# A change to a kernel

A Trainium2 kernel in raw Bass. Each change is traced through the code before it is run; then its result is given, and at the end why.

## The inputs

From the reference program:

~~~python
D_MODEL = 2048
BATCH = 1
SEQ = 256
DEPTH = 2
CHUNK = 64
EPS = 1e-6
D_MIX = D_MODEL
D_LRU = D_MIX // 2
LRU_BLOCKS = 16
LRU_BLOCK = D_LRU // LRU_BLOCKS
CONV_WIDTH = 4
LRU_C = 8.0
HEAD_DIM = 64
N_Q_HEADS = (D_MIX - D_LRU) // HEAD_DIM
N_KV_HEADS = 2
Q_PER_KV = N_Q_HEADS // N_KV_HEADS
Q_DIM = N_Q_HEADS * HEAD_DIM
KV_DIM = N_KV_HEADS * HEAD_DIM
IN_COLS = 2 * D_LRU + Q_DIM + 2 * KV_DIM
WINDOW = 128
WINDOW_CHUNKS = WINDOW // CHUNK
S5_GROUP = 16
S5_GROUPS = D_MODEL // S5_GROUP
S5_STATE = 64
D_FF = 4 * D_MODEL
N_EVEN = (DEPTH + 1) // 2
N_ODD = DEPTH // 2
NEG_INF = -1e30
kernel_name = "hybrid_rglru_swa_sink_s5_trunk"
~~~

The reference program's inputs, by name, type and shape:

~~~text
x: float32 [1, 256, 2048]
mix_norm_e: float32 [1, 2048]
w_in_e: float32 [1, 2048, 3328]
conv_w: float32 [1, 4, 1024]
conv_b: float32 [1, 1024]
lru_wa: float32 [1, 16, 64, 64]
lru_ba: float32 [1, 1024]
lru_wx: float32 [1, 16, 64, 64]
lru_bx: float32 [1, 1024]
lru_lambda: float32 [1, 1024]
q_gain: float32 [1, 64]
k_gain: float32 [1, 64]
sinks: float32 [1, 16]
w_out_e: float32 [1, 2048, 2048]
mix_norm_o: float32 [1, 2048]
s5_lam_re: float32 [1, 128, 64]
s5_lam_im: float32 [1, 128, 64]
s5_log_step: float32 [1, 128]
s5_b_re: float32 [1, 128, 64, 16]
s5_b_im: float32 [1, 128, 64, 16]
s5_c_re: float32 [1, 128, 16, 64]
s5_c_im: float32 [1, 128, 16, 64]
s5_d: float32 [1, 2048]
w_glu: float32 [1, 2048, 4096]
ffn_norm: float32 [2, 2048]
w_up: float32 [2, 2048, 8192]
w_down: float32 [2, 8192, 2048]
~~~

## The kernel

This version passes the check below. Parts that the changes do not touch are left out, as marked.

~~~python
from contextlib import ExitStack, contextmanager
import math
import concourse.bass as bass
from concourse import mybir
F32 = mybir.dt.float32
F32R = mybir.dt.float32r
ACT = mybir.ActivationFunctionType
ALU = mybir.AluOpType
AX = mybir.AxisListType
P = 128
D = 2048
L = 256
KC = D // P
# ... lines 14 to 28 left out
NT = 64
TPC = 4
SH = 16
CT = 4
NC4 = L // CT
# ... lines 34 to 45 left out
P_GT = P_XB + 4
P_OUT = P_GT + 4
P_MLP0 = P_OUT + 8
# ... lines 49 to 53 left out
G_MIX0, G_MIX1, G_FF0, G_FF1, C_D, C_CW, C_CB = 0, 16, 32, 48, 64, 80, 112
# ... lines 55 to 58 left out
class Tally:
# ... lines 60 to 70 left out
    def wait(self, eng, n=1):
        self.skip(n)
        eng.wait_ge(self.sem, self.value)
# ... lines 74 to 87 left out
def trunk_kernel(nc, x, mix_norm_e, w_in_e, conv_w, conv_b, lru_wa, lru_ba, lru_wx, lru_bx, lru_lambda,
                 q_gain, k_gain, sinks, w_out_e, mix_norm_o, s5_lam_re, s5_lam_im, s5_log_step,
                 s5_b_re, s5_b_im, s5_c_re, s5_c_im, s5_d, w_glu, ffn_norm, w_up, w_down, out):
    w_in, w_out, w_gl = w_in_e[0], w_out_e[0], w_glu[0]
    ctx = ExitStack()
    with ctx:
# ... lines 94 to 100 left out
        xT = sb("xT", [P, KC, L])
# ... lines 102 to 118 left out
        with ExitStack() as o:
            bc = sb("bc", [P, 2, 2, KC * HD], on=o)
            lamp = sb("lamp", [P, 2, NT, CT], on=o)
            ep = sb("ep", [P, 2, NT, CT], on=o)
            t4 = sb("t4", [P, 4, TPC, SH, CT], on=o)
            bp = sb("bp", [P, 2, 2, TPC, SH, CT], on=o)
            stg = sb("stg", [P, 2, S_ALL], on=o)
            kx = sb("kx", [P, KC, TPC * SH], on=o)
            kd1 = sb("kd1", [P, 2, TPC, SH], on=o)
        with ExitStack() as o:
# ... lines 129 to 135 left out
            uc = sb("uc", [P, 2, 2, CT, NC4], on=o)
# ... lines 137 to 154 left out
        cross = sb("cross", [P, 2, 2, L])
# ... lines 156 to 161 left out
        with ExitStack() as o:
            cti = sb("cti", [P, 2, TPC, HD + 2 * SH], on=o)
# ... lines 164 to 178 left out
        dcol = sb("dcol", [P, NT])
        idm = sb("idm", [P, SH])
        comb = sb("comb", [P, P + CT])
# ... lines 182 to 195 left out
        bc_loaded = sem("bc_loaded")
# ... lines 197 to 208 left out
        unit_done = sem("unit_done")
        crossed = sem("crossed")
        pair_read = sem("pair_read")
# ... lines 212 to 216 left out
        x_final = sem("x_final")
        squared = sem("squared")
        rms_sum = sem("rms_sum")
# ... lines 220 to 261 left out
        d_loaded = sem("d_loaded")
# ... lines 263 to 282 left out
        s5_y = sem("s5_y")
        s5_ge = sem("s5_ge")
        s5_hi = sem("s5_hi")
        zeroed = sem("zeroed")
        out_t = sem("out_t")
        out_c = sem("out_c")
        block = ctx.enter_context(nc.Block())
        braw = bc[:, 0].rearrange("p k (j h) -> p k j h", h=SH)
        craw = bc[:, 1].rearrange("p k (c n) -> p k c n", c=KC)
        kshift = bc.rearrange("p w k (c n) -> p (w k) c n", c=KC)
        kdir = stg.rearrange("p b (c n) -> p (b c) n", n=TPC * HD)
        identg = ident.rearrange("p (t g h) -> p g t h", t=TPC, g=2)
        W = [s5w[:, k, :] for k in range(20)]
        step, a, hb, tmp, s2, c2, ac, ea, th = W[:9]
        lre, lim = lcol[:, 0, :], lcol[:, 1, :]
        em1, mask, t1, t2_, sinb, cosb, X, Y = W[9:17]
        cr, ci, n2 = coef[:, 0, :], coef[:, 1, :], W[19]
        S = [ls[:, k, :] for k in range(6)]
        def steps_of(c):
            return slice(TPC * c, TPC * c + TPC)
        def win_bank():
            return px[:, 0:2, 0:4 * (HD + SH)].rearrange("p b (t n) -> p b t n", t=2)
        def ct_bank():
            return px[:, 2, 0:2 * HD].rearrange("p (k n) -> p k n", k=2)
        def ct_of(c, k):
            return cti[:, c % 2, :, k * (HD + SH):k * (HD + SH) + SH]
        def v_bank():
            return px[:, 0, :].rearrange("p (t k n) -> p t k n", t=TPC, k=2)
        def y_bank():
            return px[:, 2, 0:L].rearrange("p (t n) -> p t n", t=TPC)
        def rho_bank():
            return px[:, 1, :].rearrange("p (t k n) -> p t k n", t=TPC, k=2)
        def g_bank():
            return px[:, 3, :].rearrange("p (t k n) -> p t k n", t=TPC, k=2)
        def glu_unit(u):
            s, h = divmod(u, 2)
            return s, (P_GLU + h) % 2
        def slot_of(c):
            return slot[:, c % NSLOT, :] if c % NSLOT < NSLOT - 1 else slot_last[:, :]
        def cos_of(c):
            return slot_of(c)[:, S_COS:S_SIN].rearrange("p (t n) -> p t n", t=TPC).unsqueeze(2)\
                .to_broadcast([P, TPC, 2, NC4])
        def sin_of(c):
            return slot_of(c)[:, S_SIN:S_ALL].rearrange("p (t k n) -> p t k n", t=TPC, k=2)
        root18 = pb[0:NH, 0].rearrange("p n q -> p (n q)")[:, 0:L]
        def out_unit(u):
            return (u // 2, 2 + u % 2) if u < 8 else (u % 4, (u - 8) // 4)
        def out_banks(p):
            b = 2 * ((P_OUT + p) % 2)
            return ps[:, b:b + 2, :] if p < 2 else px[:, 2 * (p - 2):2 * (p - 2) + 2, :]
        def squares_of(j, c):
            return pt[:, j % 2].rearrange("p n q -> p (n q)")[:, c * L:c * L + L]
        def wide_root(half):
# ... lines 336 to 341 stand in the diff
            return 4 + 41 * c // 15
        def gain(col):
            return pcol[:, bass.ds(col, 1)]
        def double_pairs(eng, n_pairs, body, *per_pair, first=0, last=0):
            for j in range(first):
                body(j, j % 2)
            mid = (n_pairs - first - last) // 2
            if mid:
                with trips(eng, mid, *per_pair) as i:
                    body(i * 2 + first, 0)
                    body(i * 2 + (first + 1), 1)
            for j in range(n_pairs - last, n_pairs):
                body(j, j % 2)
        @block.sync
        def _(sp):
            def load_pair(g, wide, row0, col0, turn=0):
                for s in range(NU):
                    if not (isinstance(g, int) and g == 0):
                        sp.wait_ge(lo_split, (g - 1) * NU + (s + 1))
                    src = wide[bass.ds(row0 + (s + turn) % NU * UK * P, UK * P), bass.ds(col0, TW)]
                    sp.dma_start(raw[:, s], src.rearrange("(c p) n -> p c n", p=P)).then_inc(landed[s], 16)
            def load_mlp(g0, layer, quarters=QTR):
                with sp.Fori(0, quarters) as q:
                    with sp.Fori(0, 8) as j:
                        load_pair(q * 16 + j + g0, w_up[layer], 0, q * D + j * TW)
                    with sp.Fori(0, 8) as j:
                        load_pair(q * 16 + j + (g0 + 8), w_down[layer], q * D, j * TW)
            def load_x(b):
                sp.dma_start(xin[:, :, bass.ts(b, 512)], x[0].rearrange("(a p) d -> p a d", p=P)[:, :, bass.ts(b, 512)])\
                    .then_inc(x_loaded[b], 16)
            def load_first(u):
                s, h = divmod(u, 2)
                if u >= NU:
                    sp.wait_ge(lo_split, u - NU + 1)
                src = w_in[s * UK * P:(s + 1) * UK * P, QKV0 + h * TW:QKV0 + (h + 1) * TW]
                sp.dma_start(raw[:, u % NU], src.rearrange("(c p) n -> p c n", p=P)).then_inc(landed[u % NU], 16)
            load_x(0)
            load_first(0)
            load_x(1)
            load_first(1)
            load_first(2)
            load_x(2)
            load_first(3)
            load_x(3)
            for u in range(NU, 2 * NU):
                load_first(u)
            load_pair(P_Q + 2, w_in, 0, 2 * TW + QKV0)
            sp.wait_ge(zeroed, 1)
            for k, w in enumerate((lru_wa, lru_wx)):
                for h in range(2):
                    half = slice(64 * h, 64 * h + 64)
                    sp.dma_start(wax[half, k, :, half],
# ... lines 394 to 397 left out
            for u in range(4 * NU):
                p, s = out_unit(u)
                sp.wait_ge(lo_split, P_OUT * NU + u - NU + 1)
                src = w_out[s * UK * P:(s + 1) * UK * P, p * TW:(p + 1) * TW]
                sp.dma_start(raw[:, u % NU], src.rearrange("(c p) n -> p c n", p=P)).then_inc(landed[u % NU], 16)
            for j in range(4, 8):
                load_pair(P_OUT + j, w_out, 0, j * TW)
# ... lines 405 to 431 left out
            for c in range(KC):
                sp.wait_ge(s5_ge, c + 1)
                sp.dma_start(y_d[c].rearrange("(t q) (j n) -> (q j) t n", t=TPC, j=CT), yb[:, c % 2])\
# ... lines 435 to 457 left out
        def _(pe):
# ... lines 459 to 491 left out
            def pair(g, d, A, ready=None, base=0, per_unit=0, turn=0, beside=None, freed=None):
                b = 2 * d
                if freed is not None:
                    pe.wait_ge(pair_read, freed)
                elif not (isinstance(g, int) and g < 2):
                    pe.wait_ge(pair_read, g - 1)
                for s in range(NU):
                    pe.wait_ge(lo_split, g * NU + (s + 1))
                    if ready is not None:
                        pe.wait_ge(ready, base + per_unit * (s + 1))
                    for t in range(2):
                        for c in range(UK):
                            n = s * UK + c
                            k = (n + turn * UK) % KC
                            cols = slice(t * P, t * P + P)
                            wide = lambda: mm(ps[:, b + t, :], Wh[:, s, c, cols], A[:, k, :],
                                              start=(n == 0), stop=(n == KC - 1))
                            half = lambda: mm(ps[:, b + t, 0:L], Wl[:, s, c, cols], A[:, k, 0:L],
                                              start=False, stop=False)
                            if n == KC - 1:
                                half()
                                last = wide()
                            else:
                                wide()
                                last = half()
                    last.then_inc(unit_done, 1)
                    if beside:
                        beside(s)
            def channel_sum(n):
                pe.wait_ge(squared, 8 * n - (n > 3))
                mm(sum_bank(n), ones[:, :], ss[:, 0], start=True, stop=False)
                mm(sum_bank(n), ones[:, :], ss[:, 1], start=False, stop=True).then_inc(rms_sum, 1)
            def phase(g0, n, A, **ready):
                def body(j, d):
                    pair(j + g0, (g0 + d) % 2, A, **ready)
                double_pairs(pe, n, body)
# ... lines 528 to 559 left out
            last.then_inc(rms_sum, 1)
# ... lines 561 to 567 left out
            pair(2, 0, A1)
            head_sums(0)
            head_sums(1)
            for g in range(3, P_XB):
                pair(g, g % 2, A1)
# ... lines 573 to 648 left out
            for g in range(P_XB, P_OUT):
                pair(g, g % 2, A1, beside=lambda s: beside((g - P_XB) * NU + s))
            for u in range(4 * NU):
                p, s = out_unit(u)
                if u == 0:
                    pe.wait_ge(pair_read, P_OUT - 1)
                if u == 2:
                    pe.wait_ge(pair_read, P_OUT)
# ... lines 657 to 660 left out
                pe.wait_ge(lo_split, P_OUT * NU + u + 1)
# ... lines 662 to 677 left out
            for j in range(4):
                pair(P_OUT + 4 + j, (P_OUT + j) % 2, A2, freed=P_OUT + 1 + j if j < 2 else None)
            def s5_c_columns(c):
                if c == 0:
                    pe.wait_ge(bc_loaded, 64)
                if c >= 1:
                    pe.wait_ge(ct_ready, c)
                for k in range(2):
                    for g in range(2):
                        last = mm(ct_bank()[64 * g:64 * g + 64, k, :], craw[:, k, c, :], identg[:, g], start=True, stop=True)
                last.then_inc(ct_mm, 1)
            def s5_rows_and_kernels(c):
# ... lines 690 to 696 left out
                for t in range(TPC):
                    for k in range(2):
                        for g in range(2):
                            own = slice(64 * g, 64 * g + 64)
                            n = k * (HD + SH)
                            last = mm(win_bank()[own, t // 2, t % 2, n:n + HD + SH],
                                      bp[own, c % 2, k, t].rearrange("p h j -> p (h j)"),
                                      cti[own, c % 2, t, k * SH:k * SH + HD + SH], start=True, stop=True)
# ... lines 705 to 711 left out
            def mlp(g0, a1_at, a1_unit, a2_at, norm, last_hook=None, hook=None):
                def up(j, d, q=0, quarter0=True):
                    pair(q * 16 + j + g0, (g0 + d) % 2, A1, a1_ready, a1_at, a1_unit)
                    if quarter0 and isinstance(j, int) and j == 0:
                        channel_sum(norm)
                def down(j, d, q=0):
                    pair(q * 16 + j + (g0 + 8), (g0 + d) % 2, A2, a2_ready, q * 8 + a2_at, 2)
# ... lines 719 to 726 left out
                else:
                    double_pairs(pe, 8, up, first=2)
                    double_pairs(pe, 8, down)
                    with pe.Fori(1, QTR - 1) as q:
                        double_pairs(pe, 8, lambda j, d: up(j, d, q, False))
                        double_pairs(pe, 8, lambda j, d: down(j, d, q))
                double_pairs(pe, 8, lambda j, d: up(j, d, QTR - 1, False))
# ... lines 734 to 737 left out
                double_pairs(pe, 8, last_down, last=2 if last_hook else 0)
# ... lines 739 to 768 left out
            def position_sum(squares, first, last):
                for k in range(2):
                    for j in range(CT):
                        done = mm(sum_bank(3)[:, 0:NC4], comb[:, (CT - j) % CT:(CT - j) % CT + P], squares[:, k, j::CT],
                                  start=first and (k, j) == (0, 0), stop=last and (k, j) == (1, CT - 1))
# ... lines 774 to 777 left out
            position_sum(cross[:, (P_GLU - 1) % 2], False, True).then_inc(rms_sum, 1)
# ... lines 779 to 815 left out
            def frames_major(i):
                pe.wait_ge(x_final, 73 + i)
                if i >= 2:
                    pe.wait_ge(out_c, i - 1)
                for a in range(2):
                    for c in range(2):
                        last = nc.tensor.transpose(px[:, i % 2, (2 * a + c) * P:(2 * a + c + 1) * P],
                                                   xT[:, 2 * i + c, a * P:a * P + P], ident[:, :])
# ... lines 824 to 830 left out
        def _(act):
            fn = nc.scalar.activation
            act.dma_start(prow[0:KC, :], mix_norm_e[0].rearrange("(c p) -> c p", p=P)).then_inc(gain_loaded, 16)
            hi = Tally(op_hi)
            xf = Tally(x_final)
# ... lines 836 to 848 left out
            def pair(g, d, nxt=True, before=None, beside=None, late=0):
                if nxt:
                    for s in range(NU - late):
                        split(g + 1, s)
                        if beside:
                            beside(s)
                if before:
                    before()
                act.wait_ge(unit_done, (g + 1) * NU)
                cross_terms(d)
                for s in range(NU - late, NU):
                    split(g + 1, s)
            def rms():
                act.preload_act_table(ACT.Sqrt)
                var.wait(act)
                root.inc(fn(rs[:, :], nv[:, :], ACT.Sqrt))
            def operand_from_x(j, col):
                xf.wait(act)
                for c in range(2):
                    last = fn(A1[:, bass.ds(j * 2 + c, 1), 0:L], xT[:, bass.ds(j * 2 + c, 1), :], ACT.Copy,
                              scale=gain(j * 2 + (col + c)))
                hi.inc(last)
            act.wait_ge(gain_ready, 1)
            for i in range(KC // 2):
                act.wait_ge(xt_done, i + 1)
                src = px[:, i % 3, :].rearrange("p (c t) -> p c t", c=2)
                fn(xT[:, 2 * i:2 * i + 2, :], src, ACT.Copy).then_inc(x_copied, 1)
                for c in range(2):
                    last = fn(A1[:, 2 * i + c, 0:L], src[:, c], ACT.Copy, scale=gain(G_MIX0 + 2 * i + c))
                hi.inc(last)
# ... lines 879 to 896 left out
            pair(2, 0)
# ... lines 898 to 903 left out
            pair(3, 1)
            pair(4, 0)
# ... lines 906 to 921 left out
            def attended(i):
# ... lines 923 to 925 left out
                hi.inc(fn(A2[:, LC + i, 0:L], px[:, 3, 0:L], ACT.Copy))
# ... lines 927 to 936 left out
                    act.wait_ge(qk_var, 1)
                    fn(root18[:, :], nv[0:NH, :], ACT.Sqrt).then_inc(qk_root, 1)
                if n == SLOT_Q:
                    act.wait_ge(kd_ready, 1)
                    act.dma_start(kd[64:P, 0, :], kvT[0:64, 0, :]).then_inc(kd_loaded, 16)
                    act.dma_start(kd[0:64, 1, :], kvT[64:P, 0, :]).then_inc(kd_loaded, 16)
                i, odd = divmod(n - ATT0, 2)
                if odd and 0 <= i < LC:
                    softmax_exp(i)
                if not odd and 0 <= i - 2 < LC:
                    copy_probs(i - 2)
                if odd and 0 <= i - 2 < LC:
                    attended(i - 2)
                if 0 <= n - GATE0 < LC:
                    if n == GATE0:
                        act.wait_ge(lru_sp, 1)
                    else:
                        gate_tanh(n - GATE0 - 1)
                    gates(n - GATE0)
                if n == GATE0 + LC:
                    gate_tanh(LC - 1)
                if n == GATE0 + LC + 1:
                    for c in range(LC):
                        fn(lr[:, c], lr[:, c], ACT.Exp, scale=ls[:, 5, c:c + 1]).then_inc(lru_a, 1)
            for g in range(P_XB, P_OUT):
                pair(g, g % 2, beside=lambda s: beside((g - P_XB) * NU + s))
            def out_split(u):
                split(P_OUT + u // NU, u % NU)
            def decay_root(h):
                act.wait_ge(lru_m2, h + 1)
                fn(lt[:, 4 * h:4 * h + 4], lt[:, 4 * h:4 * h + 4], ACT.Sqrt).then_inc(lru_m, 1)
            def lru_high(h):
                act.wait_ge(lru_u, LC)
                for c in range(4 * h, 4 * h + 4):
                    act.wait_ge(lru_y, c + 1)
                    hi.inc(fn(A2[:, c, 0:L], gT[:, c], ACT.Copy))
            out_split(4)
            decay_root(0)
            out_split(5)
            decay_root(1)
            out_split(6)
            act.wait_ge(g_ready, 4)
            for c in range(0, LC, 4):
                fn(gT[:, c:c + 4], gT[:, c:c + 4], ACT.Gelu_apprx_tanh).then_inc(lru_h, 1)
            out_split(7)
            lru_high(0)
            out_split(8)
            out_split(9)
            out_split(10)
            lru_high(1)
            for u in range(11, 16):
                out_split(u)
            for p in range(4):
# ... lines 990 to 1002 stand in the diff
                    fn(xin.rearrange("p a (i d) -> p a i d", i=8)[:, :, i, :],
                       px[:, i % 2, :].rearrange("p (a d) -> p a d", a=2), ACT.Copy).then_inc(out_c, 1)
            def mlp(g0, final, hook=None, last_hook=None):
                def up(j, d, q=0, quarter0=True, beside=None):
                    pair(q * 16 + j + g0, (g0 + d) % 2, beside=beside,
                         before=rms if quarter0 and isinstance(j, int) and j == 0 else None)
                    hid.wait(act)
                    c = (g0 + d) % 2
                    hi.inc(fn(A2[:, bass.ds(j * 2, 2), 0:L], cross[:, c], ACT.Copy))
                def down(j, d, q=0, nxt=True, beside=None, late=0):
                    pair(q * 16 + j + (g0 + 8), (g0 + d) % 2, nxt=nxt, beside=beside, late=late)
                if hook:
                    for q in range(QTR - 1):
                        for j in range(8):
                            up(j, j % 2, q, q == 0, beside=lambda s: hook(q * 16 + j, s))
                        for j in range(8):
                            down(j, j % 2, q, beside=lambda s: hook(q * 16 + 8 + j, s))
                else:
                    double_pairs(act, 8, up, (hi, 2), (hid, 2), first=2)
                    double_pairs(act, 8, down)
                    with trips(act, QTR - 2, (hi, 8), (hid, 8)) as q:
                        double_pairs(act, 8, lambda j, d: up(j, d, q + 1, False), (hi, 2), (hid, 2))
                        double_pairs(act, 8, lambda j, d: down(j, d, q + 1))
                double_pairs(act, 8, lambda j, d: up(j, d, QTR - 1, False), (hi, 2), (hid, 2))
                xf.skip(8 * (QTR - 1))
                if not final:
                    for j in range(8):
                        down(j, j % 2, QTR - 1, beside=lambda s: last_hook(j, s), late=1 if j == 7 else 0)
                    last_hook(8, 2)
                else:
                    def last_down(j, d):
                        if isinstance(j, int):
                            store_frames(j)
                        down(j, d, QTR - 1, nxt=not (isinstance(j, int) and j == 7))
                    double_pairs(act, 8, last_down, last=2)
                    store_frames(8)
            def s5_c_columns(c):
                act.wait_ge(ct_mm, c + 1)
                if c >= 2:
                    act.wait_ge(wout_ready, c - 1)
                    act.wait_ge(k_mm, c - 1)
                for k, sign in enumerate((1.0, -1.0)):
                    last = fn(ct_of(c, k), ct_bank()[:, k].rearrange("p (t h) -> p t h", t=TPC), ACT.Copy, scale=sign)
                last.then_inc(ct_ready, 1)
            def s5_b_rows(c):
                act.wait_ge(k_mm, c + 1)
                if c >= 2:
                    act.wait_ge(stg_stored[c % 2], 16 * (c // 2))
                fn(stg[:, c % 2, S_IN:S_OUT].rearrange("p (b t n) -> p b t n", b=2, t=2),
                   win_bank()[:, :, :, SH:SH + 2 * HD], ACT.Copy).then_inc(win_ready, 1)
            def prepare(n, s):
                for c in range(KC):
# ... lines 1055 to 1058 left out
            def scaled_input(j, s):
                if j >= 1 and s == 2:
                    i, b = j - 1, (j - 1) % 2
                    xf.wait(act)
# ... lines 1063 to 1066 left out
                    for k in range(2):
                        last = fn(uc[:, b, k], xT[:, 2 * i + k, :].rearrange("p (n j) -> p j n", j=CT), ACT.Copy,
# ... lines 1069 to 1091 left out
            var.wait(act)
# ... lines 1093 to 1108 left out
            def glu_gate(j, c):
                act.wait_ge(pair_read, j + (P_GLU + 1))
                gate.inc(fn(cross[:, c], cross[:, c], ACT.Sigmoid))
                xf.wait(act)
                for k in range(2):
                    last = fn(A1[:, bass.ds(j + (k - 1), 1), 0:L], xT[:, bass.ds(j + (k - 1), 1), :], ACT.Copy,
                              scale=gain(j + (G_FF1 + k - 1)))
                hi.inc(last)
            def glu(j, d):
                c = (P_GLU + d) % 2
                pair(j + P_GLU, c)
# ... lines 1120 to 1130 left out
            with trips(act, 7, (hi, 1), (xf, 1), (gate, 1)) as i:
# ... lines 1132 to 1135 left out
        def _(dve):
            tt, ts, stt = nc.vector.tensor_tensor, nc.vector.tensor_scalar, nc.vector.scalar_tensor_tensor
            seq = Tally(dve_seq)
            hi = Tally(op_hi)
            sums = Tally(rms_sum)
# ... lines 1141 to 1148 left out
            def parameters():
# ... lines 1150 to 1156 left out
                link(nc.vector.tensor_reduce(idm[:, :], ident.rearrange("p (g h j) -> p j h g", g=2, j=CT)[:, CT - 1], AX.X,
# ... lines 1158 to 1163 left out
            for i in range(KC // 2):
                hi.wait(dve)
# ... lines 1166 to 1184 left out
            def rms():
                sums.wait(dve)
                ts(nv[:, :], sum_bank(sums.value), 1.0 / D, EPS, ALU.mult, ALU.add).then_inc(rms_var, 1)
                root.wait(dve)
                inv_root(nv[:, :], rs[:, :], nw[:, :])
            rs2 = rs[:, :].unsqueeze(1).to_broadcast([P, 2, L])
            def pair(g, d, nxt=True, before=None, beside=None, dest=None, late=0):
                if nxt:
                    for s in range(NU - late):
                        split(g + 1, s)
                        if beside:
                            beside(s)
                if before:
                    before()
                evict(g, d, dest)
# ... lines 1200 to 1204 left out
            def projection(g, d, dest, **kw):
                pair(g, d, **kw)
                link(tt(dest, cross[:, d], rs2, ALU.mult))
            def residual(j, d):
                xs = xT[:, bass.ds(j * 2, 2), :]
                tt(xs, xs, cross[:, d], ALU.add).then_inc(x_final, 1)
            def operand_from_x(j, col):
                hi.wait(dve)
                for c in range(2):
                    k = bass.ds(j + c, 1)
                    last = stt(A1[:, k, L:2 * L], xT[:, k, :], gain(j + (col + c)), A1[:, k, 0:L].bitcast(F32),
                               ALU.mult, ALU.subtract)
                last.then_inc(a1_ready, 1)
# ... lines 1218 to 1292 left out
            def attended(i):
                hi.wait(dve)
# ... lines 1295 to 1334 left out
            for g in range(P_XB, P_OUT):
                j = g - P_XB
                dest = xb[:, 2 * j:2 * j + 2, 3:3 + L] if j < 4 else gT[:, 2 * j - 8:2 * j - 6, :]
                if g < P_OUT - 1:
                    pair(g, g % 2, beside=lambda s: beside(j * NU + s))
                    tt(dest, cross[:, g % 2], rs2, ALU.mult).then_inc(xb_ready if j < 4 else g_ready, 1)
            for s in range(NU):
                split(P_OUT, s)
                beside(7 * NU + s)
            def out_split(u):
                split(P_OUT + u // NU, u % NU)
            def last_gate():
                g = P_OUT - 1
                evict(g, g % 2)
                tt(gT[:, LC - 2:LC, :], cross[:, g % 2], rs2, ALU.mult).then_inc(g_ready, 1)
            def decay_gain(h):
                c = slice(4 * h, 4 * h + 4)
                dve.wait_ge(lru_sq, h + 1)
                stt(lt[:, c], la[:, c], 1.0, lt[:, c], ALU.add, ALU.mult).then_inc(lru_m2, 1)
            def lru_input(h):
                c = slice(4 * h, 4 * h + 4)
                dve.wait_ge(lru_m, h + 1)
                dve.wait_ge(lru_u, 4 * h + 4)
                link(tt(li[:, c], li[:, c], lt[:, c], ALU.mult))
            def lru_scan(h):
                for k in range(4 * h, 4 * h + 4):
                    last = nc.vector.tensor_tensor_scan(la[:, k], lr[:, k], li[:, k], 0.0, ALU.mult, ALU.add)
                link(last)
            def lru_gated(h):
                dve.wait_ge(lru_h, h + 1)
                for k in range(4 * h, 4 * h + 4):
                    tt(gT[:, k], gT[:, k], la[:, k], ALU.mult).then_inc(lru_y, 1)
            def lru_low(h):
                for c in range(4 * h, 4 * h + 4):
                    hi.wait(dve)
                    tt(A2[:, c, L:2 * L], gT[:, c], A2[:, c, 0:L].bitcast(F32), ALU.subtract).then_inc(a2_ready, 1)
            last_gate()
            decay_gain(0)
            out_split(4)
            decay_gain(1)
            out_split(5)
            lru_input(0)
            out_split(6)
            lru_scan(0)
            out_split(7)
            lru_gated(0)
            lru_low(0)
            out_split(8)
            lru_input(1)
            out_split(9)
            lru_scan(1)
            out_split(10)
            lru_gated(1)
            lru_low(1)
            for u in range(11, 16):
                out_split(u)
            for p in range(4):
                out_split(16 + p)
# ... lines 1393 to 1407 stand in the diff
                    pair(q * 16 + j + g0, c, beside=beside,
                         before=rms if quarter0 and isinstance(j, int) and j == 0 else None)
                    link(tt(cross[:, c], cross[:, c], rs2, ALU.mult))
                    stt(cross[:, c], cross[:, c], 0.0, cross[:, c], ALU.max, ALU.mult).then_inc(hid_ready, 1)
                    hi.wait(dve)
                    k = bass.ds(j * 2, 2)
                    tt(A2[:, k, L:2 * L], cross[:, c], A2[:, k, 0:L].bitcast(F32), ALU.subtract).then_inc(a2_ready, 1)
                def down(j, d, q=0, nxt=True, beside=None, late=0):
                    c = (g0 + d) % 2
                    pair(q * 16 + j + (g0 + 8), c, nxt=nxt, beside=beside, late=late)
                    residual(j, c)
                    if late:
                        dve.wait_ge(x_final, 8 * QTR + 8)
                        xs = xT[:, 2 * j:2 * j + 2, :]
                        tt(cross[:, c], xs, xs, ALU.mult).then_inc(last_squares, 1)
                        split(q * 16 + j + (g0 + 9), NU - 1)
                if hook:
                    for q in range(QTR - 1):
                        for j in range(8):
                            up(j, j % 2, q, q == 0, beside=lambda s: hook(q * 16 + j, s))
                        for j in range(8):
                            down(j, j % 2, q, beside=lambda s: hook(q * 16 + 8 + j, s))
                else:
                    double_pairs(dve, 8, up, (hi, 2), (seq, 2), first=2)
                    double_pairs(dve, 8, down)
                    with trips(dve, QTR - 2, (hi, 8), (seq, 8)) as q:
                        double_pairs(dve, 8, lambda j, d: up(j, d, q + 1, False), (hi, 2), (seq, 2))
                        double_pairs(dve, 8, lambda j, d: down(j, d, q + 1))
                double_pairs(dve, 8, lambda j, d: up(j, d, QTR - 1, False), (hi, 2), (seq, 2))
                double_pairs(dve, 8, lambda j, d: down(j, d, QTR - 1, nxt=not (final and isinstance(j, int) and j == 7),
                                                       late=1 if not final and isinstance(j, int) and j == 7 else 0), last=2)
            def prepare(n, s):
                for c in range(KC):
                    if n == prepared_at(c) + 2 and s == 2:
                        dve.wait_ge(win_ready, c + 1)
                        dve.wait_ge(kd1_ready, c + 1)
                        to = kx[:, c].rearrange("p (b t h) -> p b t h", b=2, t=2)
                        diagonal = kd1[:, c % 2].rearrange("p (b t) h -> p b t h", b=2)
                        link(tt(to, win_bank()[:, :, :, 0:SH], diagonal, ALU.add))
                        tt(to, win_bank()[:, :, :, SH + 2 * HD:2 * SH + 2 * HD], to, ALU.add).then_inc(kx_ready, 1)
            mlp(P_MLP0, False, prepare)
            sums.wait(dve)
            ts(nv[:, 0:NC4], sum_bank(3)[:, 0:NC4], 1.0 / D, EPS, ALU.mult, ALU.add).then_inc(rms_var, 1)
            root.wait(dve)
            inv_root(nv[:, 0:NC4], rss[:, :], nw[:, 0:NC4], done=rss_ready)
            def s5_rotate(c):
                dve.wait_ge(s5_v, c + 1)
                if c >= 2:
                    dve.wait_ge(s5_z, c - 1)
                tt(ab[:, c % 2, 0], v_bank(), cos_of(c), ALU.mult)
                tt(ab[:, c % 2, 1], v_bank(), sin_of(c), ALU.mult).then_inc(s5_rot, 1)
            def s5_scan(c):
# ... lines 1460 to 1479 left out
            def glu_gate(j, c):
                gate.wait(dve)
                link(tt(cross[:, c], cross[:, c], cross[:, 1 - c], ALU.mult))
                xs = xT[:, bass.ds(j - 1, 2), :].rearrange("p c (n i) -> p c i n", i=CT)
                tt(xs, xs, cross[:, c].rearrange("p c (i n) -> p c i n", i=CT), ALU.add).then_inc(x_final, 1)
                operand_from_x(j - 1, G_FF1)
            def glu(j, d):
                c = (P_GLU + d) % 2
                pair(j + P_GLU, c)
# ... lines 1489 to 1497 left out
            with trips(dve, 7, (hi, 1), (seq, 1), (gate, 1)) as i:
# ... lines 1499 to 1502 left out
        def _(pool):
            tt = nc.gpsimd.tensor_tensor
            seq = Tally(pool_seq)
            xf = Tally(x_final)
# ... lines 1507 to 1512 left out
            link(nc.gpsimd.memset(comb[:, 0::CT], 1.0))
# ... lines 1514 to 1524 left out
            rows(G_FF0, ffn_norm[0], KC)
            rows(G_FF1, ffn_norm[1], KC)
            rows(C_D, s5_d[0], KC)
# ... lines 1528 to 1546 left out
            def zero_squares():
                link(nc.gpsimd.memset(ss[:, :, :], 0.0))
            sqd = Tally(squared, 8)
            def add_squares(xs):
                sqd.again(pool)
                link(tt(sq[:, :, :], xs, xs, ALU.mult))
                sqd.inc(tt(ss[:, :, :], ss[:, :, :], sq[:, :, :], ALU.add))
# ... lines 1554 to 1594 left out
                link(tt(X, X, t1, ALU.subtract))
                mul(Y, rho[:, :], sinb)
                mul(cr, X, lre)
                mul(t1, Y, lim)
                link(tt(cr, cr, t1, ALU.add))
                pool.wait_ge(s5_inverse, 2)
                mul(cr, cr, n2)
                mul(ci, Y, lre)
                mul(t1, X, lim)
                link(tt(ci, ci, t1, ALU.subtract))
                tt(ci, ci, n2, ALU.mult).then_inc(s5_small, 1)
                pool.wait_ge(s5_small, 1)
            def softplus():
                pool.wait_ge(s5_inverse, 3)
                mul(S[2], S[1], S[2])
                mul(S[3], S[2], S[2])
                ts(S[4], S[3], 1.0 / 15, ALU.mult)
                ts(S[4], S[4], 1.0 / 13, ALU.add)
                for k in (11, 9, 7, 5, 3, 1):
                    mul(S[4], S[4], S[3])
                    ts(S[4], S[4], 1.0 / k, ALU.add)
                mul(S[4], S[4], S[2])
                ts(S[5], pcol2[:, C_LAM:C_LAM + LC], -1.0, ALU.mult)
                ts(S[5], S[5], 0.0, ALU.max)
                ts(S[4], S[4], 2.0, ALU.mult)
                link(tt(S[4], S[4], S[5], ALU.add))
                ts(S[4], S[4], LRU_C, ALU.mult)
                nc.gpsimd.tensor_scalar(S[5], S[4], -1.0, None, ALU.mult).then_inc(lru_sp, 1)
            s5_coefficients()
            softplus()
            for j in range(4):
                c = slice(2 * j, 2 * j + 2)
                pool.wait_ge(xb_ready, j + 1)
                def column(k):
                    return pcol[:, k + 2 * j:k + 2 * j + 2].unsqueeze(2).to_broadcast([P, 2, L])
                link(tt(xc[:, c], xb[:, c, 0:L], column(C_CW), ALU.mult))
                for k in range(1, 4):
                    link(tt(sq[:, :, :], xb[:, c, k:k + L], column(C_CW + k * LC), ALU.mult))
                    link(tt(xc[:, c], xc[:, c], sq[:, :, :], ALU.add))
                tt(xc[:, c], xc[:, c], column(C_CB), ALU.add).then_inc(conv_done, 1)
            def norm_squares(count, skip):
                pool.wait_ge(rms_sum, count - 1)
                xf.skip(skip)
                zero_squares()
                with trips(pool, KC // 2, (xf, 1), (seq, 1), (sqd, 1)) as i:
                    xf.wait(pool)
                    add_squares(xT[:, bass.ds(i * 2, 2), :])
            for c in range(LC):
                pool.wait_ge(gates_sg, c + 1)
                tt(li[:, c], li[:, c], xc[:, c], ALU.mult).then_inc(lru_u, 1)
            for c in range(0, LC, 4):
                pool.wait_ge(lru_a, c + 4)
# ... lines 1647 to 1660 stand in the diff
                       for w in range(4)]
                c0, s0 = cos[:, :, 0:n], sin[:, :, 0:n]
                c1, s1 = [v[:, :, n - 1:n].to_broadcast([P, count, n]) for v in (cos, sin)]
                link(tt(tmp[0], c0, c1, ALU.mult))
                link(tt(tmp[1], s0, s1, ALU.mult))
                link(tt(tmp[2], s0, c1, ALU.mult))
                link(tt(tmp[3], c0, s1, ALU.mult))
                tt(cos[:, :, n:2 * n], tmp[0], tmp[1], ALU.subtract)
                link(tt(sin[:, :, n:2 * n], tmp[2], tmp[3], ALU.add))
            pool.wait_ge(s5_small, 1)
            nc.gpsimd.tensor_copy(turn8[:, 0, :, 0], rot4[:, 0, :])
# ... lines 1672 to 1678 stand in the diff
                link(tt(shape(1), a[1], b[1], ALU.mult))
                link(tt(shape(2), a[0], b[1], ALU.mult))
                link(tt(shape(3), a[1], b[0], ALU.mult))
                link(tt(out_re, shape(0), shape(1), ALU.subtract))
                link(tt(out_im, shape(2), shape(3), ALU.add))
            def power(i):
                return [lamp[:, k, :, i - 1] for k in range(2)]
            def weight(j):
                return [ep[:, k, :, j] for k in range(2)]
            for k in range(2):
                link(nc.gpsimd.tensor_copy(power(1)[k], lam[:, k, :]))
                link(nc.gpsimd.tensor_copy(weight(CT - 1)[k], coef[:, k, :]))
            product(*power(2), power(1), power(1))
            product(*power(3), power(2), power(1))
            product(*power(4), power(2), power(2))
            for i in range(1, CT):
                product(*weight(CT - 1 - i), weight(CT - 1), power(i))
            pool.wait_ge(bc_loaded, 64)
            pool.wait_ge(d_loaded, 16)
            def b_powers(c):
                if c >= 2:
                    pool.wait_ge(k_mm, c - 1)
                braws = [braw[:, k, steps_of(c)].unsqueeze(3).to_broadcast([P, TPC, SH, CT]) for k in range(2)]
                weights = [ep[:, k, steps_of(c)].unsqueeze(2).to_broadcast([P, TPC, SH, CT]) for k in range(2)]
                link(tt(t4[:, 0], braws[0], weights[0], ALU.mult))
                link(tt(t4[:, 1], braws[1], weights[1], ALU.mult))
                link(tt(t4[:, 2], braws[0], weights[1], ALU.mult))
                link(tt(t4[:, 3], braws[1], weights[0], ALU.mult))
                tt(bp[:, c % 2, 0], t4[:, 0], t4[:, 1], ALU.subtract)
                tt(bp[:, c % 2, 1], t4[:, 2], t4[:, 3], ALU.add).then_inc(bp_ready, 1)
                if c >= 2:
                    pool.wait_ge(kx_ready, c - 1)
                tt(kd1[:, c % 2], idm[:, :].unsqueeze(1).to_broadcast([P, TPC, SH]),
                   dcol[:, steps_of(c)].unsqueeze(2).to_broadcast([P, TPC, SH]), ALU.mult).then_inc(kd1_ready, 1)
            def turns(c):
                if c >= 2:
                    pool.wait_ge(stg_stored[c % 2], 16 * (c // 2))
                cos = stg[:, c % 2, S_COS:S_SIN].rearrange("p (t n) -> p t n", t=TPC)
                sin = stg[:, c % 2, S_SIN:S_ALL].rearrange("p (t k n) -> p t k n", t=TPC, k=2)
                nc.gpsimd.tensor_copy(cos[:, :, 0:8], turn8[:, 0, steps_of(c)])
                link(nc.gpsimd.tensor_copy(sin[:, :, 0, 0:8], turn8[:, 1, steps_of(c)]))
                for n in (8, 16, 32):
                    double_turns(cos, sin[:, :, 0], TPC, n)
                link(nc.gpsimd.tensor_scalar(sin[:, :, 1], sin[:, :, 0], -1.0, None, ALU.mult))
            def c_powers(c):
                pool.wait_ge(ct_ready, c + 1)
                pool.wait_ge(bp_ready, min(c + 2, KC))
                cs = [ct_of(c, k).unsqueeze(3).to_broadcast([P, TPC, SH, CT]) for k in range(2)]
                ls_ = [lamp[:, k, steps_of(c)].unsqueeze(2).to_broadcast([P, TPC, SH, CT]) for k in range(2)]
                to = stg[:, c % 2, S_OUT:S_DIR].rearrange("p (t k h i) -> p t k h i", t=TPC, k=2, i=CT)
                link(tt(t4[:, 0], cs[0], ls_[0], ALU.mult))
                link(tt(t4[:, 1], cs[1], ls_[1], ALU.mult))
                link(tt(t4[:, 2], cs[1], ls_[0], ALU.mult))
# ... lines 1732 to 1738 left out
            for g in range(2):
                own = slice(64 * g, 64 * g + 64)
                nc.gpsimd.tensor_copy(cti[own, :, :, SH:SH + HD].rearrange("p b t n -> p (b t) n"),
# ... lines 1742 to 1756 left out
            for i in range(CT):
                for j in range(i + 1):
                    pool.dma_start(kshift[j::CT, i], kx[CT - 1 - i + j::CT]).then_inc(kd_shifted, 16)
# ... lines 1760 to 1762 left out
            for i in range(CT):
                last = nc.gpsimd.tensor_copy(kdir.rearrange("p c (n i) -> p i c n", i=CT)[:, i], kshift[:, i])
# ... lines 1765 to 1768 left out
            def input_rows(i):
# ... lines 1770 to 1773 left out
                pool.dma_start(us[:, 2 * i:2 * i + 2].rearrange("p c t n -> p (c t) n"),
                               u_d[2 * i:2 * i + 2].rearrange("c (t q) (j n) -> (q j) (c t) n", t=TPC, j=CT))\
                    .then_inc(u_loaded[b], 16)
            pool.wait_ge(rms_sum, 2)
            xf.skip(8 * (QTR - 1))
            zero_squares()
            for i in range(KC // 2 - 1):
                xf.wait(pool)
                add_squares(xT[:, 2 * i:2 * i + 2, :])
                if i >= 1:
                    input_rows(i - 1)
            xf.skip(1)
# ... lines 1786 to 1812 left out
            norm_squares(4, 0)
_INS = ["x", "mix_norm_e", "w_in_e", "conv_w", "conv_b", "lru_wa", "lru_ba", "lru_wx", "lru_bx", "lru_lambda",
        "q_gain", "k_gain", "sinks", "w_out_e", "mix_norm_o", "s5_lam_re", "s5_lam_im", "s5_log_step",
        "s5_b_re", "s5_b_im", "s5_c_re", "s5_c_im", "s5_d", "w_glu", "ffn_norm", "w_up", "w_down"]
_OUTS = [((1, L, D), "float32")]
def kernel(**inputs):
# ... lines 1819 to 1828 left out
    for i, (shape, dtype) in enumerate(_OUTS):
# ... lines 1830 to 1835 left out
~~~

## The check

Each version is built for the chip and then run in the instruction-level simulator with its race detector on. The run must end, and the outputs must be finite and agree with the reference within bounds. A version can fail by a data race, a semaphore race, a deadlock, NaN or inf, wrong values, a read of memory that it has not written, or a refusal by the build. The simulator fills memory that was never written with NaN and refuses most reads of bytes that still belong to an earlier tile.

## Change 1, to the kernel above

~~~diff
--- before.py
+++ after.py
@@ -336,6 +336,8 @@
             return px[:, half // 2, (half % 2) * L:(half % 2) * L + L]
         def out_before(j):
             return {6: range(5), 7: range(5, 6), 8: range(6, 8)}[j]
+        def operands_behind(j):
+            return ((0, 1), (2, 3), (4, 5, 6), (7,))[j]
         def sum_bank(n):
             return px[:, 0 if n == 3 else 3, 0:L]
         def prepared_at(c):
@@ -990,13 +992,10 @@
                 out_split(16 + p)
                 act.wait_ge(unit_done, P_OUT * NU + 13 + p)
                 cross_terms((P_OUT + p) % 2, out_banks(p))
-                if p >= 1:
-                    operand_from_x(p - 1, G_FF0)
-            operand_from_x(3, G_FF0)
-            def out_pair(j, d):
-                pair(j + (P_OUT + 4), (P_OUT + d) % 2)
-                operand_from_x(j + 4, G_FF0)
-            double_pairs(act, 4, out_pair, (hi, 2), (xf, 2))
+            for j in range(4):
+                pair(P_OUT + 4 + j, (P_OUT + j) % 2)
+                for i in operands_behind(j):
+                    operand_from_x(i, G_FF0)
             def store_frames(j):
                 for i in out_before(j):
                     act.wait_ge(out_t, i + 1)
@@ -1393,15 +1392,12 @@
                 c = (P_OUT + p) % 2
                 evict(P_OUT + p, c, banks=out_banks(p))
                 residual(p, c)
-                if p >= 1:
-                    operand_from_x(p * 2 - 2, G_FF0)
-            operand_from_x(6, G_FF0)
-            def out_pair(j, d):
-                c = (P_OUT + d) % 2
-                pair(j + (P_OUT + 4), c)
+            for j in range(4):
+                c = (P_OUT + j) % 2
+                pair(P_OUT + 4 + j, c)
                 residual(j + 4, c)
-                operand_from_x(j * 2 + 8, G_FF0)
-            double_pairs(dve, 4, out_pair, (hi, 2))
+                for i in operands_behind(j):
+                    operand_from_x(2 * i, G_FF0)
             def mlp(g0, final, hook=None):
                 def up(j, d, q=0, quarter0=True, beside=None):
                     c = (g0 + d) % 2
@@ -1647,14 +1643,7 @@
                 tt(la[:, c:c + 4], lr[:, c:c + 4], lr[:, c:c + 4], ALU.mult).then_inc(lru_sq, 1)
             pool.wait_ge(a2_ready, KC)
             nc.gpsimd.memset(dcol[:, :], 0.0).then_inc(d_zero, 1)
-            for k, s5_b in enumerate((s5_b_re, s5_b_im)):
-                pool.dma_start(braw[:, k], s5_b[0].rearrange("(j g) p h -> (g p) j h", g=2)).then_inc(bc_loaded, 16)
-            for k, s5_c in enumerate((s5_c_re, s5_c_im)):
-                pool.dma_start(craw[:, k], s5_c[0].rearrange("g h p -> (g h) p").rearrange("(c p) n -> p c n", p=P))\
-                    .then_inc(bc_loaded, 16)
             pool.wait_ge(d_zero, 1)
-            pool.dma_start(dcol[CT - 1::CT, :], s5_d[0].rearrange("(t q) -> q t", q=2 * SH), allow_slow_non_contiguous=True)\
-                .then_inc(d_loaded, 16)
             nc.gpsimd.memset(stg[:, :, S_DIR:S_COS], 0.0).then_inc(d_zero, 1)
             def double_turns(cos, sin, count, n):
                 tmp = [t4[:, w].rearrange("p t h j -> p (t h j)")[:, 0:count * n].rearrange("p (t n) -> p t n", t=count)
@@ -1672,7 +1661,24 @@
             link(nc.gpsimd.tensor_copy(turn8[:, 1, :, 0], rot4[:, 1, :]))
             for n in (1, 2, 4):
                 double_turns(turn8[:, 0], turn8[:, 1], NT, n)
-            norm_squares(2, 0)
+            def load_b(k, s5_b):
+                pool.dma_start(braw[:, k], s5_b[0].rearrange("(j g) p h -> (g p) j h", g=2)).then_inc(bc_loaded, 16)
+            def load_c(k, s5_c):
+                pool.dma_start(craw[:, k], s5_c[0].rearrange("g h p -> (g h) p").rearrange("(c p) n -> p c n", p=P))\
+                    .then_inc(bc_loaded, 16)
+            pool.wait_ge(rms_sum, 1)
+            zero_squares()
+            for i in range(KC // 2):
+                xf.wait(pool)
+                add_squares(xT[:, 2 * i:2 * i + 2, :])
+                if i == 5:
+                    load_b(0, s5_b_re)
+                if i == 6:
+                    load_b(1, s5_b_im)
+            load_c(0, s5_c_re)
+            load_c(1, s5_c_im)
+            pool.dma_start(dcol[CT - 1::CT, :], s5_d[0].rearrange("(t q) -> q t", q=2 * SH), allow_slow_non_contiguous=True)\
+                .then_inc(d_loaded, 16)
             def product(out_re, out_im, a, b):
                 shape = lambda n: t4[:, n, 0:TPC].rearrange("p t h j -> p (t h j)")[:, 0:NT]
                 link(tt(shape(0), a[0], b[0], ALU.mult))
~~~

### Trace

1. Hunks in diff order.
 - Helper `operands_behind(j)`: (0,1), (2,3), (4,5,6), (7,).
 - ACT: three in-loop `operand_from_x(p - 1, ...)` and `operand_from_x(3, ...)` go. Pairs P_OUT+4..7 become a Python loop with the eight operand calls behind them. Touches A1 low columns, xT, x_final, op_hi.
 - DVE: the same regrouping. Touches A1 high columns, a1_ready, op_hi.
 - Pool: the braw, craw and dcol DMAs leave their place after `a2_ready`.
 - Pool: `norm_squares(2, 0)` is unrolled, with the b loads at i = 5 and 6, and the c and dcol loads after the loop. Touches bc_loaded, d_loaded, ss, sq, squared.

2. Are all operands made once, with matching counts? 2+2+3+1 = 8 calls covering i = 0..7. ACT uses channels 2i and 2i+1. DVE gets `2 * i`, with `bass.ds(j + c, 1)`, so the same channels. The old DVE arguments were 0, 2, 4, 6, 8, 10, 12, 14: the same set. op_hi rises by 8 and a1_ready by 8, as before. Python unrolling needs no per-trip correction. Counts agree.

3. Deadlock between ACT and DVE? DVE issues residuals 0..3 in the p loop. In trip j it runs residual j+4 before its operands. ACT trip 0 waits for x_final steps 1 and 2, trip 2 for steps 5, 6 and 7, trip 3 for step 8. Step 7 comes from residual(6), issued in DVE trip 2 before DVE's `hi.wait`. Step 8 comes from residual(7) in trip 3. No cycle.

4. Could the later A1 writes meet old readers? A1 readers are pairs below P_OUT. Moving the writes later only lengthens the distance. The next A1 reader, the MLP, waits with `pe.wait_ge(ready, base + per_unit * (s + 1))`. Closed by a1_ready.

5. Pool loop. `norm_squares(2, 0)` began with `pool.wait_ge(rms_sum, 1)`, a zero skip and `zero_squares()`. The new text keeps the wait and the clear. Each of the 8 trips waits for one x_final step and adds one `squared`. Trip 0 handles channels 0:2, trip 3 channels 6:8, trip 7 channels 14:16. Equivalent.

6. Moved DMAs. bc overlays an earlier scope. `pool.wait_ge(a2_ready, KC)` still stands ahead of all of them, so they start only later than before. The four loads still total 64 on bc_loaded. Pool reads braw after `pool.wait_ge(bc_loaded, 64)`, and PE waits for the same 64. The dcol load still follows `pool.wait_ge(d_zero, 1)`, and its reader follows `pool.wait_ge(d_loaded, 16)`. `product` between them reads lam, coef and t4, not bc. Operand shapes are unchanged. Waiting for the complete total answers the warning about DMAs sharing a semaphore.

7. Waits that left with the removed ACT block. At p = 1 `operand_from_x(0)` did `xf.wait(act)` for residual(0), at p = 2 for residual(1), at p = 3 for residual(2), and the call after the loop for residual(3). Did they protect anything besides xT? ACT calls `cross_terms((P_OUT + p) % 2, out_banks(p))`. DVE evicts, then `residual(p, c)` reads `cross[:, c]`. cross has two slots, so p = 0 and p = 2 share one, and p = 1 and p = 3 share the other. The body of cross_terms is left out. Its index matches evict's default slot, and the cross buffer is the natural destination of its copy.

8. What now orders ACT cross_terms at p = 2 after DVE's evict and residual(0)? ACT waits for `unit_done, P_OUT * NU + 13 + p`, i.e. local unit count 15. `out_unit(14)` gives (2, 1), the last unit of pair 2. PE waits for `lo_split, P_OUT * NU + u + 1`, local count 15. DVE issued that in `for u in range(11, 16): out_split(u)`, before evict(0). The lru_low results are also before the loop. So unit_done 15 implies nothing about evict(0) or residual(0).

9. Could ACT's own splits close it? Before cross_terms at p = 2 comes `out_split(18)`. Its raw load waits for `lo_split` at local 18 - 4 + 1 = 15, again produced before the DVE loop. Any weight slot reuse by four units looks back to unit 14, also before it. The split body is omitted, but reuse gives no need for residual(0). PE's waits `pair_read, P_OUT - 1` and `P_OUT` concern earlier pairs. Part of the PE unit loop is omitted, yet pairs 2 and 3 use px banks from out_banks, not banks emptied by pairs 0 and 1.

10. Compare an ordinary pair g. ACT waits for unit_done of g, PE waits for lo_split of g, and DVE issued those splits in pair(g-1), after residual(g-2). DVE is strict FIFO, so ordinary pairs close the slot reuse without a wait in cross_terms. At P_OUT+4 the last needed split is `out_split(19)` in DVE trip p = 3, after residual(2). At P_OUT+5 the splits follow residual(3). Those close. Only p = 2 and p = 3 lack the chain: at p = 3 local unit 16 was also split before the loop, so cross_terms there can meet residual(1).

11. Run by hand: ACT finishes cross_terms for slot A at p = 0 and for slot B at p = 1, then splits 18. With PE's 16 units complete it may overwrite slot A while DVE is still in `out_split(16)`, evict(0) or residual(0). Previously x_final >= 1 had to be met first, at p = 1. The Trainium skill's architecture page says engines run independently and order only through semaphores, so FIFO within each does not order this pair. The printed lines offer no replacement wait.

12. Weighing: operand counts, Pool's DMAs and squares hold. The removed x_final waits also guarded the two-slot cross buffer in the interleaved output phase. The race detector should flag ACT's cross write at p = 2 against DVE's evict or residual of p = 0, ahead of any value comparison. The remaining doubt is a hidden wait inside cross_terms or split. The forecast is a data race.

Verdict before the run: it fails with a data race (chance of passing: 24 in 100).

### Result

The version failed with a data race.

~~~text
RaceCondition: Single-core race (core 0)
WRITE(cross) without proper synchronization with prior op READ(cross) which is DVE instruction #286, but this WRITE is only synchronized with DVE instructions through #282.
Prior Instruction I-12722 : DVE TensorTensor wait:S[pair_read]>=14 out=[dt.float32@xT_set:[[4096, 128], [1, 512]]] in=[dt.float32@xT_set:[[4096, 128], [1, 512]], dt.float32@cross_set+512:[[1024, 128], [1, 512]]] op=AluOpType.add  update:S[x_final]++1
Current Instruction I-10115 : ACT Activation wait:S[unit_done]>=67 out=[dt.float32@cross_set+512:[[1024, 128], [1, 512]]] in=[dt.float32@px_set+256:[[2048, 128], [512, 2], [1, 256]], 0, 1, 0] func=ActivationFunctionType.Copy  update:S[crossed]++1
~~~

## Trying a fix

Step 8 found it. Writer: ACT `cross_terms` at p = 2 (`unit_done` 67 = 13 * 4 + 15). Reader: DVE #286, `residual(0)`, slot 1 (`cross` offset 512). The patch restores `x_final` waits directly before `cross_terms`, covering step 10's p = 3 case too.

~~~diff
--- before.py
+++ after.py
@@ -992,4 +992,6 @@
                 out_split(16 + p)
                 act.wait_ge(unit_done, P_OUT * NU + 13 + p)
+                if p >= 2:
+                    act.wait_ge(x_final, p - 1)
                 cross_terms((P_OUT + p) % 2, out_banks(p))
             for j in range(4):
~~~

At p = 2 the wait needs `residual(0)`, at p = 3 `residual(1)`, the last DVE readers of the slots. Neither residual needs later ACT work, so no cycle arises. A direct wait leaves the `xf` tally at zero, so the regrouped operands still wait for 1 to 8. Later pairs are ordered through their splits. The remaining risk is a second fault in the moved loads or in left-out lines. Chance of passing: 86 in 100.

The patched version passed the check.

The pass confirms that the `x_final` waits before `cross_terms` close the reported race and that no second fault showed in the check; the patched version was not run on a chip. It is a cure: the reuse is now ordered, and the regrouping and moved loads stay. ACT gives up running `cross_terms` ahead of the residual two trips back. The p = 3 wait was not tested alone.

## Why change 1 failed

The rule that decides is the architecture page's in the Trainium skill: engines run independently and only semaphores order them. Before change 1, `xf.wait(act)` inside `operand_from_x(p - 1, G_FF0)` protected the slots: its wait at p = 1 came before `cross_terms` of p = 2, and its wait at p = 2 before that of p = 3. A chip can be harmed too: ACT may overwrite a product that DVE has yet to add (not run).

The trace in hindsight. Steps 8 and 9 decided it, and they hold: local unit count 15 follows only splits that DVE issues before its p loop. Recounted, `out_unit(14)` is (2, 1), the last unit of pair 2; `18 - 4 + 1 = 15` holds; so do the eight operand calls and the 64 on bc_loaded. Steps 7 and 9 rested on the left-out bodies of cross_terms and split. The message settles that ACT writes cross there and that no hidden wait reaches residual(0). Step 10's claim on p = 3 against residual(1) is likely: the message does not name it, but the patched version waits for it too. Step 10's chain for the pairs from P_OUT+4 on agrees with the pass, which has no added wait there. Step 6 is wrong in a detail: `product` reads lamp, ep and t4, while lam and coef are read by the copies before its calls. None of these is bc, so the point of the step stands.

To carry over. When work is moved, list each semaphore wait that moves with it, and check whether the next write of each reused buffer is still ordered after the other engine's last read, above all where the matmul inputs were prepared several trips ahead.
